# A change to a kernel

A Trainium2 kernel in Tile. Each change is traced through the code before it is run; then its result is given, and at the end why.

## The inputs

From the reference program:

~~~python
D_MODEL = 1024
BATCH = 1
SEQ = 512
DEPTH = 2
HEAD_DIM = 64
ROT_DIM = HEAD_DIM // 4
ROPE_THETA = 500000.0
Q_BLOCK = 128
EPS = 1e-6
NEG = -1e30
PLE_DIM = 256
DA_HEADS = 4
DA_QK = DA_HEADS * 2 * HEAD_DIM
DA_VDIM = 2 * HEAD_DIM
DA_WIDTH = DA_HEADS * DA_VDIM
DSA_HEADS = 8
DSA_WIDTH = DSA_HEADS * HEAD_DIM
IDX_HEADS = 8
IDX_DIM = 64
DSA_TOPK_MAX = 256
NSA_GROUPS = 2
NSA_HPG = 4
NSA_HEADS = NSA_GROUPS * NSA_HPG
NSA_WIDTH = NSA_HEADS * HEAD_DIM
KV_C = NSA_GROUPS * HEAD_DIM
CMP_LEN = 32
CMP_STRIDE = 16
CMP_HIDDEN = 128
SLC_BLOCK = 64
SLC_TOPN_MAX = 16
WINDOW = 512
FORCE_SCORE = 1e4
BRANCH_WIDTH = 512
N_BRANCH = 3
IN_SPLITS = (
    DA_QK, DA_QK, DA_WIDTH, BRANCH_WIDTH,
    DSA_WIDTH, HEAD_DIM, HEAD_DIM, BRANCH_WIDTH,
    IDX_HEADS * IDX_DIM, IDX_DIM, IDX_HEADS,
    NSA_WIDTH, KV_C, KV_C, KV_C, KV_C, KV_C, KV_C,
    BRANCH_WIDTH, NSA_HEADS * 3,
    N_BRANCH * D_MODEL,
)
N_IN = sum(IN_SPLITS)
kernel_name = "hybrid_diff_dsa_nsa_trunk"
def setup_inputs(seed: int = 0) -> dict:
    key = jax.random.key(seed)
    ks = jax.random.split(key, 20)
    def nrm(k, shape, scale):
        return jax.random.normal(k, shape, jnp.float32) * scale
    L, D = DEPTH, D_MODEL
    return {
        "x": nrm(ks[0], (BATCH, SEQ, D), 1.0),
        "p": nrm(ks[1], (DEPTH, BATCH, SEQ, PLE_DIM), 1.0),
        "positions": jnp.broadcast_to(jnp.arange(SEQ, dtype=jnp.int32)[None, :], (BATCH, SEQ)),
        "norm_g": 1.0 + nrm(ks[2], (L, D), 0.02),
        "w_in": nrm(ks[3], (L, D, N_IN), D ** -0.5),
        "diff_lambda": nrm(ks[4], (L, 4, HEAD_DIM), 0.1),
        "diff_subln_g": 1.0 + nrm(ks[5], (L, DA_VDIM), 0.02),
        "cmp_pe_k": nrm(ks[6], (L, CMP_LEN, HEAD_DIM), 0.1),
        "cmp_w1_k": nrm(ks[7], (L, CMP_LEN, HEAD_DIM, CMP_HIDDEN), (CMP_LEN * HEAD_DIM) ** -0.5),
        "cmp_w2_k": nrm(ks[8], (L, CMP_HIDDEN, HEAD_DIM), CMP_HIDDEN ** -0.5),
        "cmp_pe_v": nrm(ks[9], (L, CMP_LEN, HEAD_DIM), 0.1),
        "cmp_w1_v": nrm(ks[10], (L, CMP_LEN, HEAD_DIM, CMP_HIDDEN), (CMP_LEN * HEAD_DIM) ** -0.5),
        "cmp_w2_v": nrm(ks[11], (L, CMP_HIDDEN, HEAD_DIM), CMP_HIDDEN ** -0.5),
        "w_up": nrm(ks[12], (L, N_BRANCH, BRANCH_WIDTH, D), BRANCH_WIDTH ** -0.5),
        "w_out": nrm(ks[13], (L, D, D), D ** -0.5),
        "ple_norm_g": 1.0 + nrm(ks[14], (L, D), 0.02),
        "w_ple": nrm(ks[15], (L, PLE_DIM, D), PLE_DIM ** -0.5),
        "w_ple_gate": nrm(ks[16], (L, D, D), D ** -0.5),
        "final_norm_g": 1.0 + nrm(ks[17], (D,), 0.02),
    }
def setup_inputs(seed=0):
    import zlib
    import numpy as np
    out = dict(_drawn_inputs(seed))
    spreads = {}
    factors = {'norm_g': 3.873,
     'diff_subln_g': 8.0,
     'cmp_pe_k': 8.0,
     'cmp_w1_k': 3.009,
     'cmp_w2_k': 2.949,
     'cmp_pe_v': 5.053,
     'ple_norm_g': 117.28,
     'final_norm_g': 23.841}
    for name, (base, spread) in spreads.items():
        noise = np.random.default_rng([zlib.crc32(name.encode()), seed]).standard_normal(out[name].shape)
        drawn = base * np.exp(spread * noise) if base else spread * noise
        out[name] = __import__('jax').numpy.asarray(drawn.astype(out[name].dtype))
    for name, factor in factors.items():
        out[name] = (out[name] * factor).astype(out[name].dtype)
    return out
~~~

## The kernel

This version passes the check below. Parts that the changes do not touch are left out, as marked.

~~~python
import itertools
import math
import numpy as np
import concourse.bacc as bacc
import concourse.bass as bass
import concourse.tile as tile
from concourse import mybir
from concourse._compat import with_exitstack
from concourse.bass_utils import run_bass_kernel_spmd
F32 = mybir.dt.float32
F32R = mybir.dt.float32r
I32 = mybir.dt.int32
AF = mybir.ActivationFunctionType
ALU = mybir.AluOpType
AX = mybir.AxisListType
L, D, S, P = 2, 1024, 512, 128
KT, NQ = D // P, S // P
EPS = 1e-6
NEG = -1e30
USED = -3e38
NCMP, CW = 31, 32
ROUNDS = 16
NQB = 6
PV_LAG = 3
POOL_OUT = (2, 5)
A_TOPK = (0, 0, 1, 1)
C_TOPK = (0, 0, 1, 1)
NRAW = 4
NWS = 4
LO_V = 4
NKB = 10
THETA = 500000.0
SPLITS = (
    ("a_q", 512), ("a_k", 512), ("a_v", 512), ("a_g", 512),
    ("b_q", 512), ("b_k", 64), ("b_v", 64), ("b_g", 512),
    ("i_q", 512), ("i_k", 64), ("i_w", 8),
    ("c_q", 512), ("c_kc", 128), ("c_vc", 128), ("c_ks", 128), ("c_vs", 128),
    ("c_kw", 128), ("c_vw", 128), ("c_g", 512), ("c_bg", 24), ("merge", 3072),
)
OFF = {}
_o = 0
for _n, _w in SPLITS:
    OFF[_n] = (_o, _w)
    _o += _w
def _cols(name, lo=0, n=None):
    o, w = OFF[name]
    return np.arange(o + lo, o + lo + (w - lo if n is None else n))
CPERM = np.concatenate([np.arange((g * 4 + t) * 64, (g * 4 + t) * 64 + 64) for t in range(4) for g in range(2)])
def _feature_tiles():
    tiles = {}
    for t in range(4):
        tiles["IQ", t] = _cols("i_q", 128 * t, 128)
# ... lines 53 to 68 left out
FT = _feature_tiles()
UNIT = {k: i for i, k in enumerate(FT)}
# ... lines 71 to 78 left out
NU = len(UNIT)
TOKC = np.concatenate([_cols("i_w"), _cols("c_bg"), _cols("b_v"), _cols("c_vs"), _cols("c_vw")])
NTOK = len(TOKC)
SM = {}
# ... lines 83 to 87 left out
NSM = _o
CO = {}
# ... lines 90 to 93 left out
NCO = _o
SWAP = list(range(8, 16)) + list(range(8)) + list(range(16, 32))
def _parts(value, widths):
    out, rest = [], value
    for bits in widths:
        e = math.floor(math.log2(abs(rest)))
        q = 2.0 ** (e - bits + 1)
        part = math.floor(rest / q) * q
        out.append(float(part))
        rest -= part
    out.append(float(np.float32(rest)))
    return out
@with_exitstack
def trunk_kernel(ctx, tc, xT, pT, pos, freq, W, WK, small, con, out):
    nc = tc.nc
    V, G, A, T = nc.vector, nc.gpsimd, nc.scalar, nc.tensor
    PS = bass.MemoryType.PSUM
    Q_LO, ROPE_ADD, BR_LO = G, V, V
    cp = ctx.enter_context(tc.tile_pool(name="cp", bufs=1))
    lp = ctx.enter_context(tc.tile_pool(name="lp", bufs=1))
    bp = ctx.enter_context(tc.tile_pool(name="bp", bufs=8))
    wp = ctx.enter_context(tc.tile_pool(name="wp", bufs=2))
    sp = ctx.enter_context(tc.tile_pool(name="sp", bufs=4))
    pp = ctx.enter_context(tc.tile_pool(name="pp", bufs=3, space=PS))
    dp = ctx.enter_context(tc.tile_pool(name="dp", bufs=1, space=bass.MemoryType.DRAM))
    uid = [0]
    def nm(s):
        uid[0] += 1
        return "%s_%d" % (s, uid[0])
    def sb(tag, shape=(P, S), dt=F32, pool=None, bufs=None):
        return (pool or sp).tile(list(shape), dt, tag=tag, name=nm(tag), bufs=bufs)
    def ps(tag, bufs):
        return pp.tile([P, S], F32, tag=tag, name=nm(tag), bufs=bufs)
    def mm_ps():
        return ps("mm", 3)
    def at_ps():
        return ps("at", 5)
    sc_ps = tr_ps = pv_ps = at_ps
    def tmp(dt=F32):
        return sb("t", dt=dt, bufs=5)
    def f(t):
        return t.bitcast(F32)
    posi = cp.tile([P, NQ], I32, name="posi")
    nc.scalar.dma_start(posi, pos)
    inv = cp.tile([P, 8], F32, name="inv")
    nc.scalar.dma_start(inv, freq)
    consts = cp.tile([P, NCO], F32, name="consts")
    ident = consts[:, CO["ident"][0] : CO["ident"][1]]
    mask = consts[:, CO["mask"][0] : CO["mask"][1]]
    cmask = consts[:, CO["cmask"][0] : CO["cmask"][1]]
    valid = consts[:, CO["valid"][0] : CO["valid"][1]]
    ones = cp.tile([P, P], F32, name="ones")
    V.memset(ones, 1.0)
    def rsqrt(y, v, n):
        h = sb("ni", (P, n), I32, bufs=2)
        t = sb("nt", (P, n), bufs=2)
        V.tensor_scalar(h, v.bitcast(I32), 1, None, ALU.logical_shift_right)
        V.tensor_scalar(y.bitcast(I32), h, -1.0, 1597463007.0, ALU.mult, ALU.add)
        for _ in range(3):
            V.tensor_tensor(t, y, y, ALU.mult)
            V.scalar_tensor_tensor(t, t, -0.5, v, ALU.mult, ALU.mult)
            V.scalar_tensor_tensor(y, t, 1.5, y, ALU.add, ALU.mult)
    def square(sums, x):
        sq = tmp()
        A.activation(sq, x, AF.Square)
        sums["n"] = sums.get("n", 0) + 1
        if 1 < sums["n"] < KT:
            before = sums.get("acc", sums.get("last"))
            if "acc" not in sums:
                sums["acc"] = sb("g", bufs=3)
            V.tensor_tensor(sums["acc"], before, sq, ALU.add)
        sums["last"] = sq
    def rms_stats(sums):
        pst = tr_ps()
        for b in range(NQ):
            c = slice(b * P, (b + 1) * P)
            T.matmul(pst[:, b : b + 1], sums["acc"][:, c], ones[:, 0:1], start=True, stop=False)
            T.matmul(pst[:, b : b + 1], sums["last"][:, c], ones[:, 0:1], start=False, stop=True)
        ms = sb("ms", (P, NQ), bufs=2)
        V.tensor_scalar(ms, pst[:, 0:NQ], 1.0 / D, EPS, ALU.mult, ALU.add)
        rstd = sb("rstd", (P, NQ), bufs=2)
        rsqrt(rstd, ms, NQ)
        prb = tr_ps()
        dg = tmp()
        for b in range(NQ):
            V.tensor_scalar(dg[:, b * P : (b + 1) * P], ident, rstd[:, b : b + 1], None, ALU.mult)
        T.matmul(prb, ones, dg, start=True, stop=True)
        R = sb("R", bufs=1)
        A.copy(R, prb)
        return rstd, R, prb
    lo_turn = [0]
    def load_raw(src):
        raw = sb("raw", (P, S), pool=wp, bufs=NRAW)
        nc.sync.dma_start(raw[:, : src.shape[1]], src)
        return raw
    def weights(src, n):
        his, los = [], []
        step = S // n * n
        for c in range(0, src.shape[1], step):
            w = min(step, src.shape[1] - c)
            raw = load_raw(src[:, c : c + w])
            hi = sb("whi", (P, S), F32R, pool=wp, bufs=NWS)
            lo = sb("wlo", (P, S), F32R, pool=wp, bufs=NWS)
            A.copy(hi[:, :w], raw[:, :w])
            lo_turn[0] += 1
            eng = V if lo_turn[0] % LO_V == 0 else G
            eng.tensor_tensor(lo[:, :w], raw[:, :w], f(hi)[:, :w], ALU.subtract)
            his += [hi[:, k : k + n] for k in range(0, w, n)]
            los += [lo[:, k : k + n] for k in range(0, w, n)]
        return his, los
    posf = cp.tile([P, NQ], F32, name="posf")
    ang = cp.tile([P, NQ, 8], F32, name="ang")
    kk = cp.tile([P, NQ, 8], F32, name="kk")
    MAGIC = 12582912.0
    PI = 3.1415925
    sin8 = cp.tile([P, NQ, 8], F32, name="sin8")
    cos8 = cp.tile([P, NQ, 8], F32, name="cos8")
    nsin8 = cp.tile([P, NQ, 8], F32, name="nsin8")
    A.activation(sin8[:, 0, 0:1], ones[:, 0:1], AF.Sin)
    def angles():
        V.tensor_copy(posf, posi)
        V.tensor_tensor(ang, posf[:, :, None].to_broadcast([P, NQ, 8]),
                        inv[:, None, :].to_broadcast([P, NQ, 8]), ALU.mult)
        for period, widths in ((2 * math.pi * 4096, (7,) * 7), (2 * math.pi, (12, 12))):
            V.tensor_scalar(kk, ang, float(np.float32(1.0 / period)), None, ALU.mult)
            V.tensor_scalar(kk, kk, MAGIC, None, ALU.add)
            V.tensor_scalar(kk, kk, -MAGIC, None, ALU.add)
            for part in _parts(period, widths):
                V.scalar_tensor_tensor(ang, kk, -part, ang, ALU.mult, ALU.add)
        V.tensor_scalar(ang, ang, PI, -PI, ALU.min, ALU.max)
        A.activation(sin8, ang, AF.Sin)
        V.tensor_scalar(kk, ang, -1.0, None, ALU.mult)
        V.tensor_tensor(kk, kk, ang, ALU.max)
        V.tensor_scalar(kk, kk, -1.0, math.pi / 2, ALU.mult, ALU.add)
        A.activation(cos8, kk, AF.Sin)
        V.tensor_scalar(nsin8, sin8, -1.0, None, ALU.mult)
    base = []
    def rope_tables(R):
        scaled = []
        for name, fill, first, second in (("cosb", 1.0, cos8, cos8), ("sinb", 0.0, nsin8, sin8)):
            ex = tmp()
            exv = ex.rearrange("p (b h d) -> p b h d", b=NQ, h=2)
            G.memset(ex, fill)
            for h in range(2):
                V.tensor_copy(exv[:, :, h, 0:8], first)
                V.tensor_copy(exv[:, :, h, 8:16], second)
            pt = tr_ps()
            for b in range(NQ):
                T.transpose(pt[:, b * P : (b + 1) * P], ex[:, b * P : (b + 1) * P], ident)
            tb = tmp()
            A.copy(tb, pt)
            dt = dp.tile([P, S], F32, name=name)
            nc.scalar.dma_start(dt, tb)
            base.append(dt)
            scaled.append(sb(name, bufs=1))
            V.tensor_tensor(scaled[-1], pt, R, ALU.mult)
        return scaled
    sums = {}
    for l in range(L):
        sm = lp.tile([P, NSM], F32, tag="small", name=nm("small"))
        nc.scalar.dma_start(sm, small[l])
        def par(name, a=0, n=None):
            s0, s1 = SM[name]
            return sm[:, s0 + a : (s1 if n is None else s0 + a + n)]
        have = {}
        if l == 0:
            have["w"] = weights(W[l, UNIT["IKBK", 0]], P)
            xs = []
            for d in range(KT):
                t = sb("X", pool=bp)
                nc.sync.dma_start(t, xT[:, d, :])
                xs.append(t)
            nc.scalar.dma_start(consts, con)
            resid = [xT[:, d, :] for d in range(KT)]
        else:
            resid = []
            for d in range(KT):
                t = dp.tile([P, S], F32, name="res%d" % d)
                nc.scalar.dma_start(t, xs[d])
                resid.append(t)
        def scaled_split(xs, gname):
            his, los = [], []
            for d in range(KT):
                hi = sb("HI", dt=F32R, pool=bp)
                lo = sb("LO", dt=F32R, pool=bp)
                g = par(gname, d, 1)
                A.activation(hi, xs[d], AF.Copy, scale=g)
                V.scalar_tensor_tensor(lo, xs[d], g, f(hi), ALU.mult, ALU.subtract)
                his.append(hi)
                los.append(lo)
            return his, los
        HI, LO = scaled_split(xs, "ng")
        if l == 0:
            angles()
        def tok_product(pieces, n, evac, banks):
            banks = [bank() for bank in banks]
            for q in range(4):
                hi, lo = weights(pieces[q], n)
                for b in range(NQ):
                    c = slice(b * P, (b + 1) * P)
                    for k in range(2):
                        kt = 2 * q + k
                        T.matmul(banks[b][:, :n], HI[kt][:, c], hi[k], start=kt == 0, stop=False)
                        T.matmul(banks[b][:, :n], LO[kt][:, c], hi[k], start=False, stop=False)
                        T.matmul(banks[b][:, :n], HI[kt][:, c], lo[k], start=False, stop=kt == KT - 1)
                        yield 3 * n / 2400.0
            for b in range(NQ):
                evac(b, banks[b])
        def statistics():
            if l == 0:
                for t in xs:
                    square(sums, t)
            rstd, R, _ = rms_stats(sums)
            if l == 0:
                Cr, Sr = rope_tables(R)
            else:
                Cr, Sr = sb("cosb", bufs=1), sb("sinb", bufs=1)
                for t, b in ((Cr, base[0]), (Sr, base[1])):
                    nc.scalar.dma_start(t, b)
                    V.tensor_tensor(t, t, R, ALU.mult)
            rhalf = sb("rhalf", (P, NQ), bufs=1)
            V.tensor_scalar(rhalf, rstd, 0.5, None, ALU.mult)
            have.update(rstd=rstd, R=R, Cr=Cr, Sr=Sr, rhalf=rhalf)
        iw = sb("iw", (P, NQ, 8), bufs=1)
        gate = sb("gate", (P, NQ, 24), bufs=1)
        BV = [sb("BV%d" % b, (P, 3, 64), F32R, bufs=1) for b in range(NQ)]
        VS = [sb("VS%d" % b, (P, 4, 64), F32R, bufs=1) for b in range(NQ)]
        VW = [sb("VW%d" % b, (P, 4, 64), F32R, bufs=1) for b in range(NQ)]
        def evac_tok(b, bank):
            r, rhalf = have["rstd"][:, b : b + 1], have["rhalf"]
            V.tensor_scalar(iw[:, b, :], bank[:, 0:8], r, 8.0 ** -0.5 * 64.0 ** -0.5, ALU.mult, ALU.mult)
            A.activation(gate[:, b, :], bank[:, 8:32], AF.Tanh, scale=rhalf[:, b : b + 1])
            A.activation(BV[b][:, 0, :], bank[:, 32:96], AF.Copy, scale=r)
            V.tensor_copy(BV[b][:, 2, :], f(BV[b])[:, 0, :])
            V.scalar_tensor_tensor(BV[b][:, 1, :], bank[:, 32:96], r, f(BV[b])[:, 0, :], ALU.mult, ALU.subtract)
            for dst, c in ((VS[b], 96), (VW[b], 224)):
                src = bank[:, c : c + 128].rearrange("p (g d) -> p g d", g=2)
                A.activation(dst[:, 0:4:3, :], src, AF.Copy, scale=r)
                V.scalar_tensor_tensor(dst[:, 1:3, :], src, r, f(dst)[:, 0:4:3, :], ALU.mult, ALU.subtract)
        def product(dst, wh, wl, xh, xl):
            n = len(wh)
            for k in range(n):
                T.matmul(dst, wh[k], xh[k], start=k == 0, stop=False)
                T.matmul(dst, wh[k], xl[k], start=False, stop=False)
                T.matmul(dst, wl[k], xh[k], start=False, stop=k == n - 1)
                yield 0.65
        def proj(key, xh=None, xl=None):
            hi, lo = have.pop("w", None) or weights(W[l, UNIT[key]], P)
            p = mm_ps()
            yield from product(p, hi, lo, xh or HI, xl or LO)
            return p
        def result(gen):
            while True:
                try:
                    next(gen)
                except StopIteration as e:
                    return e.value
        def rope(p):
            z, sh = tmp(), tmp()
            V.stream_shuffle(sh, p, SWAP)
            V.tensor_tensor(z, p, Cr, ALU.mult)
            G.tensor_tensor(sh, sh, Sr, ALU.mult)
            ROPE_ADD.tensor_tensor(z, z, sh, ALU.add)
            return z
        def split(z, tag, bufs, scale=1.0, eng=V):
            hi, lo = sb(tag, dt=F32R, bufs=bufs), sb(tag, dt=F32R, bufs=bufs)
            if scale == 1.0:
                A.copy(hi, z)
                eng.tensor_tensor(lo, z, f(hi), ALU.subtract)
            else:
                A.activation(hi, z, AF.Copy, scale=scale)
                V.scalar_tensor_tensor(lo, z, scale, f(hi), ALU.mult, ALU.subtract)
            return hi, lo
        def stacks(z):
            e, o = sb("Q", dt=F32R, bufs=NQB), sb("Q", dt=F32R, bufs=NQB)
            A.copy(e[0:64], z[0:64])
            A.copy(o[64:128], z[64:128])
            Q_LO.tensor_tensor(e[64:128], z[0:64], f(e)[0:64], ALU.subtract)
            Q_LO.tensor_tensor(o[0:64], z[64:128], f(o)[64:128], ALU.subtract)
            return e, o
        def dup(z, r, scale):
            h, w = sb("K", dt=F32R, bufs=NKB), sb("K", dt=F32R, bufs=NKB)
            a, b = (slice(0, 64), slice(64, 128)) if r == 0 else (slice(64, 128), slice(0, 64))
            A.activation(h[a], z[a], AF.Copy, scale=scale)
            A.activation(h[b], z[a], AF.Copy, scale=scale)
            V.scalar_tensor_tensor(w[a], z[a], scale, f(h)[a], ALU.mult, ALU.subtract)
            G.tensor_scalar(w[b], f(w)[a], 1.0, 0.0, ALU.mult, ALU.add)
            return h, w
        def qk(dst, q, k, i):
            n = P * (i + 1)
            c = slice(i * P, (i + 1) * P)
            T.matmul(dst[:, :n], q[:, c], k[0][:, :n], start=True, stop=False)
            T.matmul(dst[:, :n], q[:, c], k[1][:, :n], start=False, stop=True)
        POFF = [0, 128, 384, 768]
        QK_US = [0.22, 0.22, 0.33, 0.44]
        TR_US = [0.44, 0.33, 0.22, 0.11]
        def causal(i):
            return mask[:, 384 - i * P : 512]
        def softmax_parts(pt, i, sc, m, st):
            n = P * (i + 1)
            blk = pt[:, POFF[i] : POFF[i] + n]
            mn = sb("mx", (P, 1), bufs=8)
            have["reduced"] = V.tensor_tensor_reduce(blk, sc[:, :n], m, 1.0, -NEG, ALU.add, ALU.min, mn)
            A.activation(blk, blk, AF.Exp, bias=mn, scale=-1.0, accum_out=st[:, i : i + 1])
        def fold(o, pvb, r):
            a, b = (slice(0, 64), slice(64, 128)) if r == 0 else (slice(64, 128), slice(0, 64))
            t = tmp()
            A.copy(t[a], pvb[b])
            V.tensor_tensor(o[a], pvb[a], t[a], ALU.add)
        def branch_tile(o):
            h, w = sb("BRh", dt=F32R, bufs=5), sb("BRl", dt=F32R, bufs=5)
            A.copy(h, o)
            BR_LO.tensor_tensor(w, o, f(h), ALU.subtract)
            return h, w
        first = [result(proj(key)) for key in (("IKBK", 0), ("IQ", 0))]
        statistics()
        rstd, R, Cr, Sr = (have[k] for k in ("rstd", "R", "Cr", "Sr"))
# ... lines 411 to 414 left out
        lsum = sb("lsum", (P, 2), bufs=1)
        V.tensor_reduce(lsum, lpr.rearrange("p (a d) -> p a d", a=2), AX.X, ALU.add)
        A.activation(lsum, lsum, AF.Exp)
        nlam = sb("nlam", (P, 1), bufs=1)
# ... lines 419 to 421 left out
        V.tensor_scalar(sub, par("sub"), 1.0 - lam_init, None, ALU.mult)
        def silu_gate(key):
            p = yield from proj(key)
            z, th = tmp(), tmp()
            V.tensor_tensor(z, p, R, ALU.mult)
            A.activation(th, z, AF.Tanh, scale=0.5)
            g = sb("g", bufs=3)
            V.scalar_tensor_tensor(g, th, 1.0, z, ALU.add, ALU.mult)
            have[key] = g
        def stacked(key):
            p = yield from proj(key)
            have[key] = stacks(rope(p))
        def keys(key, one, two):
            p = yield from proj(key)
            z = rope(p)
            have[one] = dup(z, 0, -0.125)
            have[two] = dup(z, 1, -0.125)
        def c_query(t):
# ... lines 440 to 462 left out
            have["pc", t] = pc
        def compressed(key, pe):
            p = yield from proj((key, 0))
            kv = tmp()
            V.tensor_tensor(kv, p, R, ALU.mult)
            bl = sb("P", (P, 1280), bufs=3)
# ... lines 469 to 477 left out
            have[key, 0] = blv
        def compressed2(key, unit):
            blv = have[key, 0]
            ph = mm_ps()
# ... lines 482 to 499 left out
        def compressed_k():
            hk = have["KC", 1]
            pk = mm_ps()
            T.matmul(pk[:, : 2 * NCMP], par("w2k"), hk[:, : 2 * NCMP], start=True, stop=True)
            KCb = sb("KCb", (P, 64), bufs=1)
            G.memset(KCb, 0.0)
            for g in range(2):
                rows = slice(64 * g, 64 * g + 64)
                V.tensor_copy(KCb[rows, g * CW : g * CW + NCMP], pk[rows, g * NCMP : (g + 1) * NCMP])
            have["KCb"] = KCb
            yield 0.3
# ... lines 511 to 530 left out
        def merge(n, d):
            p = yield from proj(("M%d" % n, d))
            th = tmp()
            V.tensor_tensor(th, p, R, ALU.mult)
            A.activation(th, th, AF.Tanh, scale=0.5)
            if ("raw", d) in have:
                del have["raw", d]
                V.scalar_tensor_tensor(y[d], th, 1.0, y[d], ALU.add, ALU.mult)
            else:
                ths[n, d] = th
# ... lines 541 to 556 left out
        def merge_up(n, d2):
            yield from merge(n, 2 * d2)
            yield from merge(n, 2 * d2 + 1)
            yield from rise(n, d2)
        acc = sb("acc", (P, 1152), bufs=1)
        AOFF = [None, 0, 256, 640]
        def index_scores(t):
            for r in range(2):
                h = 2 * t + r
                for i in range(1, NQ):
# ... lines 567 to 569 left out
                    rl = tmp()
                    A.activation(rl[:, :n], sc[:, :n], AF.Relu)
                    a = acc[:, AOFF[i] : AOFF[i] + n]
                    V.scalar_tensor_tensor(a, rl[:, :n], iw[:, i, h : h + 1], causal(i) if h == 0 else a,
                                           ALU.mult, ALU.subtract if h == 0 else ALU.add)
                    yield QK_US[i]
        selm = [acc[:, AOFF[i] : AOFF[i] + P * (i + 1)] for i in range(1, NQ)]
        def topk():
            for _ in range(ROUNDS):
                for a in selm:
                    m8 = sb("m8", (P, 8), bufs=3)
                    V.max(m8, a)
                    V.match_replace(a, m8, a, USED)
                    yield
            for a in selm:
                V.tensor_scalar(a, a, -2e38, -NEG, ALU.is_gt, ALU.mult)
                yield
        chain = topk()
        def background(n):
            with tc.issue_after(have["reduced"].ins):
                for _ in range(n):
                    next(chain, None)
        tails = []
        def finish():
            for _ in range(len(tails)):
                yield from tails.pop(0)()
        def attend_a(h):
            pts, sts = [], []
            for c in range(2):
                pt = sb("P", (P, 1280), bufs=3)
                st = sb("st", (P, NQ), bufs=4)
                for i in range(NQ):
                    sc = sc_ps()
                    qk(sc, have["AQ", h][c], have["AK", h, c], i)
                    softmax_parts(pt, i, sc, causal(i), st)
                    background(A_TOPK[i])
                    yield QK_US[i]
                pts.append(pt)
                sts.append(st)
                yield from finish()
            rr, cf = sb("rr", (P, 2, NQ), bufs=2), sb("cf", (P, NQ), bufs=2)
# ... lines 611 to 622 left out
                def put():
                    i, at = held.pop(0)
                    for j in range(i + 1):
                        T.matmul(po[:, i * P : (i + 1) * P], at[:, j * P : (j + 1) * P],
                                 AV[j][:, h * P : (h + 1) * P], start=j == 0, stop=j == i)
                    return 0.22 * (i + 1)
# ... lines 629 to 654 left out
                def turn():
                    tr = tr_ps()
                    for i in range(NQ):
                        c = slice(i * P, (i + 1) * P)
                        T.transpose(tr[:, c], on[:, c], ident)
                    V.scalar_tensor_tensor(on, tr, sub, have["AG", h], ALU.mult, ALU.mult)
                    have["BR0", h] = branch_tile(on)
                    yield 0.5
# ... lines 663 to 665 left out
            pt = sb("P", (P, 1280), bufs=3)
# ... lines 667 to 684 left out
            def put():
                j, c, h, w = held.pop(0)
                T.matmul(pvb[:, c], vt[j], h[:, c], start=first and j == 0, stop=False)
                T.matmul(pvb[:, c], vt[j], w[:, c], start=False, stop=last and j == NQ - 1)
                return 2 * TR_US[j]
# ... lines 690 to 703 left out
        def attend(heads, gate_key, br_key):
            o = sb("o", bufs=2)
            flat = []
            for r, (maps, before) in enumerate(heads):
                box = {}
                for m, mp in enumerate(maps):
                    flat.append((r, box, mp, m == 0, m == len(maps) - 1, before))
            def weigh_one(pt, r, box, mp, first, last, before):
                if first:
                    box["pv"] = pv_ps()
                    if before is not None:
                        before(box["pv"])
                yield from weigh(pt, mp[4], box["pv"], first and before is None, last)
                if last:
                    fold(o, box["pv"], r)
            def close():
                G.tensor_tensor(o, o, have[gate_key], ALU.mult)
                have[br_key] = branch_tile(o)
            for r, box, mp, first, last, before in flat:
                pt = yield from softmax(*mp[:4])
                yield from finish()
                def tail(a=(pt, r, box, mp, first, last, before), final=(r == 1 and last)):
                    yield from weigh_one(*a)
                    if final:
                        close()
# ... lines 729 to 732 left out
        def vtile(X, r):
            return [X[j][:, r : r + 2, :].rearrange("p a d -> p (a d)") for j in range(NQ)]
        def attend_b(t):
            heads = [([(have["BQ", t][r], have["BK"], masks_b, None, vtile(BV, r))], None) for r in range(2)]
            yield from attend(heads, ("BG", t), ("BR1", t))
# ... lines 738 to 748 left out
                def before(pvb, g=g):
                    vz = have["VCz"][:, g].rearrange("p a d -> p (a d)")
                    T.matmul(pvb, vz, ch, start=True, stop=False)
# ... lines 752 to 756 left out
        def run(*gens):
            for g in gens:
                for _ in g:
                    pass
        def weave(att, att_us, dense, dense_us):
            gens = [att, itertools.chain(*dense)]
            done, total, live = [0.0, 0.0], [att_us, dense_us], [True, True]
            while any(live):
                k = 0 if live[0] and (not live[1] or done[0] / total[0] <= done[1] / total[1]) else 1
                try:
                    done[k] += next(gens[k])
                except StopIteration:
                    live[k] = False
        U = 5.2
# ... lines 771 to 776 left out
        AV = [sb("X", pool=bp) for _ in range(NQ)]
# ... lines 778 to 793 left out
        def gate_c(t):
            return silu_gate(("CG", t))
        def query_b(t):
            return stacked(("BQ", t))
        def gate_b(t):
            return silu_gate(("BG", t))
# ... lines 800 to 804 left out
        for _ in chain:
# ... lines 806 to 814 left out
        YH, YL = [], []
        for d in range(KT):
            h, w = sb("HI", dt=F32R, pool=bp), sb("LO", dt=F32R, pool=bp)
            A.copy(h, y[d])
            V.tensor_tensor(w, y[d], f(h), ALU.subtract)
            YH.append(h)
            YL.append(w)
        xs, sums = [], {}
        for d in range(KT):
            p = result(proj(("WO", d), YH, YL))
            t = sb("X", pool=bp)
            nc.scalar.dma_start(t, resid[d])
            V.scalar_tensor_tensor(t, p, 0.25, t, ALU.mult, ALU.add)
            xs.append(t)
            square(sums, t)
        PH, PL = [], []
        for k in range(2):
            raw = sb("K", bufs=NKB)
            nc.scalar.dma_start(raw, pT[l, :, k, :])
            h, w = split(raw, "K", NKB)
            PH.append(h)
            PL.append(w)
        ple = []
        for u in range(2):
            hi, lo = weights(W[l, UNIT["PL", u]], P)
            for dd in range(4):
                p = mm_ps()
                run(product(p, hi[2 * dd : 2 * dd + 2], lo[2 * dd : 2 * dd + 2], PH, PL))
                t = sb("Q", bufs=NQB) if len(ple) < NQB else sb("o", bufs=2)
                A.copy(t, p)
                ple.append(t)
        GH, GL = scaled_split(xs, "pg")
        for d in range(KT):
# ... lines 848 to 852 left out
            V.tensor_tensor(th, p, R2, ALU.mult)
            A.activation(th, th, AF.Tanh, scale=0.5)
            V.scalar_tensor_tensor(th, th, 1.0, ple[d], ALU.add, ALU.mult)
            V.scalar_tensor_tensor(xs[d], th, 0.5, xs[d], ALU.mult, ALU.add)
            square(sums, xs[d])
    _, R, prb = rms_stats(sums)
    for d in range(KT):
        if d in POOL_OUT:
            t = sb("K", bufs=NKB)
            A.activation(t, xs[d], AF.Copy, scale=par("fg", d, 1))
            G.tensor_tensor(t, t, R, ALU.mult)
        else:
            t = tmp()
            V.scalar_tensor_tensor(t, xs[d], par("fg", d, 1), prb, ALU.mult, ALU.mult)
        nc.sync.dma_start(out[d], t)
def _tiles(m):
    k, n = m.shape
    return m.reshape(k // P, P, n // P, P).transpose(2, 1, 0, 3).reshape(n // P, P, k)
def _arrange(x, p, positions, norm_g, w_in, diff_lambda, diff_subln_g,
             cmp_pe_k, cmp_w1_k, cmp_w2_k, cmp_pe_v, cmp_w1_v, cmp_w2_v,
             w_up, w_out, ple_norm_g, w_ple, w_ple_gate, final_norm_g):
    W = np.empty((L, NU, P, 1024), np.float32)
    WK = np.empty((L, 4, P, 2 * NTOK), np.float32)
    small = np.empty((L, P, NSM), np.float32)
    for l in range(L):
        for key, c in FT.items():
            W[l, UNIT[key]] = _tiles(w_in[l][:, c])[0]
        av = w_in[l][:, _cols("a_v")].reshape(4, 2, P, 512)
        tk = w_in[l][:, TOKC].reshape(4, 2, P, NTOK)
        for q in range(4):
            W[l, UNIT["AV", q]] = av[q].transpose(1, 0, 2).reshape(P, 1024)
            WK[l, q] = tk[q].transpose(1, 0, 2).reshape(P, 2 * NTOK)
        for n in range(3):
            up = w_up[l, n]
# ... lines 887 to 898 left out
        for nm, w1 in (("C1K", cmp_w1_k), ("C1V", cmp_w1_v)):
# ... lines 900 to 902 left out
        def put(name, v):
            small[l, :, SM[name][0] : SM[name][1]] = v
# ... lines 905 to 913 left out
    con = np.zeros((P, NCO), np.float32)
    q = np.arange(P)[:, None]
    def putc(name, v):
        con[:, CO[name][0] : CO[name][1]] = v
    putc("ident", np.eye(P, dtype=np.float32))
    putc("mask", np.where(np.arange(512)[None, :] - 384 <= q, 0.0, -NEG))
    freq = np.empty((P, 8), np.float32)
# ... lines 921 to 937 left out
def kernel(**inputs):
    arrays = _arrange(**{k: np.asarray(v) for k, v in inputs.items()})
    nc = bacc.Bacc("TRN2", target_bir_lowering=False, num_devices=1)
    aps = [nc.dram_tensor(k, v.shape, mybir.dt.from_np(v.dtype), kind="ExternalInput").ap() for k, v in arrays.items()]
    out = nc.dram_tensor("out", (KT, P, S), F32, kind="ExternalOutput").ap()
    with tile.TileContext(nc) as tc:
        trunk_kernel(tc, *aps, out)
    r = run_bass_kernel_spmd(nc, [arrays], core_ids=[0])
    o = np.asarray(r.results[0]["out"]).reshape(D, S)
    return np.ascontiguousarray(o.T).reshape(1, S, D)
~~~

## The check

Each version is built for the chip and then run in the instruction-level simulator with its race detector on. The run must end, and the outputs must be finite and agree with the reference within bounds. A version can fail by a data race, a semaphore race, a deadlock, NaN or inf, wrong values, a read of memory that it has not written, or a refusal by the build. The simulator fills memory that was never written with NaN and refuses most reads of bytes that still belong to an earlier tile. Tile gives a tile its slot at its first write; tiles of one tag take their slots in the order in which the code first writes them, while other ready work may be reordered; a deadlock over slots is found when the kernel is built.

## Change 1, to the kernel above

~~~diff
--- before.py
+++ after.py
@@ -27,7 +27,6 @@
 C_TOPK = (0, 0, 1, 1)
 NRAW = 4
 NWS = 4
-LO_V = 4
 NKB = 10
 THETA = 500000.0
 SPLITS = (
@@ -103,10 +102,276 @@
         rest -= part
     out.append(float(np.float32(rest)))
     return out
+class View:
+    __slots__ = ("tile", "steps", "cells")
+    def __init__(self, tile, steps, cells):
+        self.tile, self.steps, self.cells = tile, steps, cells
+    @property
+    def shape(self):
+        return self.cells.shape
+    def __getitem__(self, key):
+        return View(self.tile, self.steps + (("getitem", key, None),), self.cells[key])
+    def rearrange(self, pattern, **sizes):
+        return View(self.tile, self.steps + (("rearrange", pattern, sizes),),
+                    _rearranged(self.cells, pattern, sizes))
+    def bitcast(self, dt):
+        return View(self.tile, self.steps + (("bitcast", dt, None),), self.cells)
+    def to_broadcast(self, shape):
+        return View(self.tile, self.steps + (("broadcast", shape, None),), np.broadcast_to(self.cells, shape))
+    def box(self):
+        a, b = int(self.cells[(0,) * self.cells.ndim]), int(self.cells[(-1,) * self.cells.ndim])
+        w = self.tile.width
+        return a // w, b // w, a % w, b % w
+    def columns(self):
+        n = 1
+        for c in self.cells.shape[1:]:
+            n *= c
+        return n
+    def put_down(self):
+        x = self.tile.put_down()
+        for kind, a, b in self.steps:
+            if kind == "getitem":
+                x = x[a]
+            elif kind == "rearrange":
+                x = x.rearrange(a, **b)
+            elif kind == "bitcast":
+                x = x.bitcast(a)
+            else:
+                x = x.to_broadcast(a)
+        return x
+def _axes(text):
+    out, group = [], None
+    for w in text.replace("(", " ( ").replace(")", " ) ").split():
+        if w == "(":
+            group = []
+        elif w == ")":
+            out.append(group)
+            group = None
+        elif group is not None:
+            group.append(w)
+        else:
+            out.append([w])
+    return out
+def _rearranged(cells, pattern, sizes):
+    left, right = [_axes(t) for t in pattern.split("->")]
+    sizes = dict(sizes)
+    flat = []
+    for group, n in zip(left, cells.shape):
+        known = 1
+        for a in group:
+            known *= sizes.get(a, 1)
+        for a in group:
+            if a not in sizes:
+                sizes[a] = n // known
+        flat += group
+    x = cells.reshape([sizes[a] for a in flat])
+    x = x.transpose([flat.index(a) for g in right for a in g])
+    out = []
+    for g in right:
+        n = 1
+        for a in g:
+            n *= sizes[a]
+        out.append(n)
+    return x.reshape(out)
+_CELLS = {}
+class Plan:
+    class Tile:
+        __slots__ = ("pool", "shape", "dt", "name", "ring", "uses", "end", "slot", "real", "width",
+                     "writes", "reads", "space", "users", "filler")
+        def put_down(self):
+            if self.real is None:
+                if self.space == "dram":
+                    self.real = self.pool.tile(list(self.shape), self.dt, name=self.name)
+                else:
+                    self.real = self.pool.tile(list(self.shape), self.dt, tag="%s%d" % (self.ring, self.slot),
+                                               name=self.name, bufs=1)
+            return self.real
+    class Op:
+        __slots__ = ("engines", "call", "args", "kw", "ins", "outs", "us", "after", "left", "next",
+                     "ready", "rank", "tiles", "start", "lag", "engine", "seq")
+    class Engine:
+        def __init__(self, plan, names):
+            self.plan, self.names = plan, names
+        def __getattr__(self, call):
+            return lambda *args, **kw: self.plan.add(self.names, call, args, kw)
+    def __init__(self, tc):
+        self.nc, self.tc = tc.nc, tc
+        self.ops, self.rings, self.size = [], {}, {}
+        self.shift = 0
+        self.sine = None
+    def engine(self, *names):
+        return Plan.Engine(self, names)
+    def tile(self, pool, shape, dt, name, ring, bufs, space="sbuf"):
+        t = Plan.Tile()
+        t.pool, t.shape, t.dt, t.name, t.ring, t.space = pool, tuple(shape), dt, name, ring, space
+        t.uses, t.end, t.slot, t.real, t.users, t.filler = 0, 0.0, None, None, [], None
+        t.writes, t.reads = [], []
+        t.width = 1
+        for c in t.shape[1:]:
+            t.width *= c
+        if space != "dram":
+            self.size[ring] = max(bufs, self.size.get(ring, 0))
+            self.rings.setdefault(ring, []).append(t)
+        if t.shape not in _CELLS:
+            _CELLS[t.shape] = np.arange(t.shape[0] * t.width, dtype=np.int32).reshape(t.shape)
+        return View(t, (), _CELLS[t.shape])
+    def add(self, names, call, args, kw):
+        op = Plan.Op()
+        op.engines, op.call, op.args, op.kw = names, call, args, kw
+        outs = [args[0]]
+        if call == "tensor_tensor_reduce":
+            outs.append(args[-1])
+        if kw.get("accum_out") is not None:
+            outs.append(kw["accum_out"])
+        op.outs = [x for x in outs if isinstance(x, View)]
+        op.ins = [x for x in list(args[1:]) + list(kw.values())
+                  if isinstance(x, View) and not any(x is o for o in outs[1:])]
+        op.seq = len(self.ops)
+        op.rank = op.seq + self.shift
+        op.next, op.ready, op.start = [], 0.0, None
+        op.after = set()
+        op.us, op.lag = self.cost(names[0], op)
+        for x in op.ins:
+            box = x.box()
+            for b, w in x.tile.writes:
+                if self.meet(b, box):
+                    op.after.add(w)
+        for x in op.outs:
+            box, t = x.box(), x.tile
+            for line in (t.writes, t.reads):
+                for b, w in line:
+                    if self.meet(b, box):
+                        op.after.add(w)
+        for x in op.ins:
+            x.tile.reads.append((x.box(), op))
+        for x in op.outs:
+            box, t = x.box(), x.tile
+            t.writes = [(b, w) for b, w in t.writes if not self.within(b, box)] + [(box, op)]
+            t.reads = [(b, w) for b, w in t.reads if not self.within(b, box) or w is op]
+        func = next((a for a in args if isinstance(a, AF)), None)
+        if func == AF.Sin:
+            self.sine = op
+        elif func in (AF.Exp, AF.Tanh) and self.sine is not None:
+            op.after.add(self.sine)
+        if names[0] == "tensor":
+            t = op.outs[0].tile
+            if t.filler is not None:
+                op.after.add(t.filler)
+            t.filler = op
+        op.after.discard(op)
+        op.tiles = {id(x.tile): x.tile for x in op.ins + op.outs}
+        op.left = len(op.after)
+        for t in op.tiles.values():
+            t.uses += 1
+            if t.space != "dram":
+                t.users.append(op)
+                op.left += 1
+        for a in op.after:
+            a.next.append(op)
+        self.ops.append(op)
+        return op
+    @staticmethod
+    def meet(a, b):
+        return a[0] <= b[1] and b[0] <= a[1] and a[2] <= b[3] and b[2] <= a[3]
+    @staticmethod
+    def within(a, b):
+        return b[0] <= a[0] and a[1] <= b[1] and b[2] <= a[2] and a[3] <= b[3]
+    def cost(self, engine, op):
+        if op.call == "dma_start":
+            return 0.65, 2.4
+        n = max(x.columns() for x in op.ins + op.outs)
+        psum = any(x.tile.space == "psum" for x in op.ins + op.outs)
+        if engine == "tensor":
+            if op.call == "transpose":
+                return 0.109, 0.25
+            n = op.outs[0].columns()
+            if op.ins[0].tile.dt == F32R:
+                return max(0.112, 0.0135 + 0.000418 * n), 0.25
+            return 2 * max(0.112, 0.0135 + n / 1200.0), 0.25
+        if engine == "vector":
+            us = 0.15 + n / 960.0
+            if n >= 128 and not psum and len(op.ins) > 1:
+                us *= 1.25
+            if op.call == "tensor_tensor_reduce":
+                us += 0.08
+            if op.call == "match_replace":
+                us += 0.08
+            return us, 0.08
+        if engine == "scalar":
+            if op.call == "copy":
+                us = 0.16 + 0.00084 * n + (0.0 if psum else 0.03)
+            else:
+                us = 0.30 + 0.00080 * n
+            if op.kw.get("accum_out") is not None:
+                us += 0.19
+            return us, 0.08
+        if op.call == "tensor_tensor":
+            return 0.08 + 0.00248 * n, 0.08
+        return 0.1 + 0.00115 * n, 0.08
+    def put_down(self):
+        names = ("tensor", "vector", "scalar", "gpsimd", "sync")
+        free = dict.fromkeys(names, 0.0)
+        can = {e: [] for e in names}
+        slots = {r: [(0.0, k) for k in range(self.size[r])] for r in self.rings}
+        line = {r: list(t) for r, t in self.rings.items()}
+        def enter(op):
+            if op.left == 0:
+                for e in op.engines:
+                    can[e].append(op)
+        def give(ring):
+            while line[ring] and slots[ring]:
+                t = line[ring].pop(0)
+                at, t.slot = min(slots[ring])
+                slots[ring].remove((at, t.slot))
+                for op in t.users:
+                    op.ready = max(op.ready, at)
+                    op.left -= 1
+                    enter(op)
+        for r in line:
+            give(r)
+        done = 0
+        while done < len(self.ops):
+            best = None
+            for e in names:
+                pick = None
+                for op in can[e]:
+                    at = max(free[e], op.ready)
+                    if pick is None or (at, op.rank) < (pick[0], pick[1].rank):
+                        pick = (at, op)
+                if pick and (best is None or pick[0] < best[0]):
+                    best = (pick[0], e, pick[1])
+            if best is None:
+                raise RuntimeError("the plan is stuck")
+            at, e, op = best
+            us, lag = (op.us, op.lag) if e == op.engines[0] else self.cost(e, op)
+            op.engine, op.start = e, at
+            free[e] = at + us
+            for x in op.engines:
+                can[x].remove(op)
+            done += 1
+            end = at + us + lag
+            for o in op.next:
+                o.ready = max(o.ready, at + us if o.engines == (e,) and op.call != "dma_start" else end)
+                o.left -= 1
+                enter(o)
+            for t in op.tiles.values():
+                t.uses -= 1
+                t.end = max(t.end, end)
+                if t.uses == 0 and t.space != "dram":
+                    slots[t.ring].append((t.end, t.slot))
+                    give(t.ring)
+        E = mybir.EngineType
+        with self.tc.manual_schedule(engines={E.PE, E.DVE, E.Activation, E.Pool, E.SP}):
+            for op in sorted(self.ops, key=lambda o: (o.start, o.seq)):
+                real = [a.put_down() if isinstance(a, View) else a for a in op.args]
+                kw = {k: a.put_down() if isinstance(a, View) else a for k, a in op.kw.items()}
+                getattr(getattr(self.nc, op.engine), op.call)(*real, **kw)
 @with_exitstack
 def trunk_kernel(ctx, tc, xT, pT, pos, freq, W, WK, small, con, out):
     nc = tc.nc
-    V, G, A, T = nc.vector, nc.gpsimd, nc.scalar, nc.tensor
+    plan = Plan(tc)
+    V, G, A, T, SY = [plan.engine(e) for e in ("vector", "gpsimd", "scalar", "tensor", "sync")]
+    VG = plan.engine("gpsimd", "vector")
     PS = bass.MemoryType.PSUM
     Q_LO, ROPE_ADD, BR_LO = G, V, V
     cp = ctx.enter_context(tc.tile_pool(name="cp", bufs=1))
@@ -121,9 +386,14 @@
         uid[0] += 1
         return "%s_%d" % (s, uid[0])
     def sb(tag, shape=(P, S), dt=F32, pool=None, bufs=None):
-        return (pool or sp).tile(list(shape), dt, tag=tag, name=nm(tag), bufs=bufs)
+        bufs = bufs or {id(bp): 8, id(wp): 2}.get(id(pool), 4)
+        return plan.tile(pool or sp, shape, dt, nm(tag), tag, bufs)
     def ps(tag, bufs):
-        return pp.tile([P, S], F32, tag=tag, name=nm(tag), bufs=bufs)
+        return plan.tile(pp, (P, S), F32, nm(tag), tag, bufs, "psum")
+    def const(name, shape, dt=F32):
+        return plan.tile(cp, shape, dt, nm(name), name, 1)
+    def dram(name):
+        return plan.tile(dp, (P, S), F32, nm(name), name, 1, "dram")
     def mm_ps():
         return ps("mm", 3)
     def at_ps():
@@ -133,16 +403,16 @@
         return sb("t", dt=dt, bufs=5)
     def f(t):
         return t.bitcast(F32)
-    posi = cp.tile([P, NQ], I32, name="posi")
-    nc.scalar.dma_start(posi, pos)
-    inv = cp.tile([P, 8], F32, name="inv")
-    nc.scalar.dma_start(inv, freq)
-    consts = cp.tile([P, NCO], F32, name="consts")
+    posi = const("posi", [P, NQ], I32)
+    A.dma_start(posi, pos)
+    inv = const("inv", [P, 8], F32)
+    A.dma_start(inv, freq)
+    consts = const("consts", [P, NCO], F32)
     ident = consts[:, CO["ident"][0] : CO["ident"][1]]
     mask = consts[:, CO["mask"][0] : CO["mask"][1]]
     cmask = consts[:, CO["cmask"][0] : CO["cmask"][1]]
     valid = consts[:, CO["valid"][0] : CO["valid"][1]]
-    ones = cp.tile([P, P], F32, name="ones")
+    ones = const("ones", [P, P], F32)
     V.memset(ones, 1.0)
     def rsqrt(y, v, n):
         h = sb("ni", (P, n), I32, bufs=2)
@@ -181,10 +451,9 @@
         R = sb("R", bufs=1)
         A.copy(R, prb)
         return rstd, R, prb
-    lo_turn = [0]
     def load_raw(src):
         raw = sb("raw", (P, S), pool=wp, bufs=NRAW)
-        nc.sync.dma_start(raw[:, : src.shape[1]], src)
+        SY.dma_start(raw[:, : src.shape[1]], src)
         return raw
     def weights(src, n):
         his, los = [], []
@@ -195,20 +464,18 @@
             hi = sb("whi", (P, S), F32R, pool=wp, bufs=NWS)
             lo = sb("wlo", (P, S), F32R, pool=wp, bufs=NWS)
             A.copy(hi[:, :w], raw[:, :w])
-            lo_turn[0] += 1
-            eng = V if lo_turn[0] % LO_V == 0 else G
-            eng.tensor_tensor(lo[:, :w], raw[:, :w], f(hi)[:, :w], ALU.subtract)
+            VG.tensor_tensor(lo[:, :w], raw[:, :w], f(hi)[:, :w], ALU.subtract)
             his += [hi[:, k : k + n] for k in range(0, w, n)]
             los += [lo[:, k : k + n] for k in range(0, w, n)]
         return his, los
-    posf = cp.tile([P, NQ], F32, name="posf")
-    ang = cp.tile([P, NQ, 8], F32, name="ang")
-    kk = cp.tile([P, NQ, 8], F32, name="kk")
+    posf = const("posf", [P, NQ], F32)
+    ang = const("ang", [P, NQ, 8], F32)
+    kk = const("kk", [P, NQ, 8], F32)
     MAGIC = 12582912.0
     PI = 3.1415925
-    sin8 = cp.tile([P, NQ, 8], F32, name="sin8")
-    cos8 = cp.tile([P, NQ, 8], F32, name="cos8")
-    nsin8 = cp.tile([P, NQ, 8], F32, name="nsin8")
+    sin8 = const("sin8", [P, NQ, 8], F32)
+    cos8 = const("cos8", [P, NQ, 8], F32)
+    nsin8 = const("nsin8", [P, NQ, 8], F32)
     A.activation(sin8[:, 0, 0:1], ones[:, 0:1], AF.Sin)
     def angles():
         V.tensor_copy(posf, posi)
@@ -242,16 +509,16 @@
                 T.transpose(pt[:, b * P : (b + 1) * P], ex[:, b * P : (b + 1) * P], ident)
             tb = tmp()
             A.copy(tb, pt)
-            dt = dp.tile([P, S], F32, name=name)
-            nc.scalar.dma_start(dt, tb)
+            dt = dram(name)
+            A.dma_start(dt, tb)
             base.append(dt)
             scaled.append(sb(name, bufs=1))
             V.tensor_tensor(scaled[-1], pt, R, ALU.mult)
         return scaled
     sums = {}
     for l in range(L):
-        sm = lp.tile([P, NSM], F32, tag="small", name=nm("small"))
-        nc.scalar.dma_start(sm, small[l])
+        sm = plan.tile(lp, (P, NSM), F32, nm("small"), "small", 1)
+        A.dma_start(sm, small[l])
         def par(name, a=0, n=None):
             s0, s1 = SM[name]
             return sm[:, s0 + a : (s1 if n is None else s0 + a + n)]
@@ -261,15 +528,15 @@
             xs = []
             for d in range(KT):
                 t = sb("X", pool=bp)
-                nc.sync.dma_start(t, xT[:, d, :])
+                SY.dma_start(t, xT[:, d, :])
                 xs.append(t)
-            nc.scalar.dma_start(consts, con)
+            A.dma_start(consts, con)
             resid = [xT[:, d, :] for d in range(KT)]
         else:
             resid = []
             for d in range(KT):
-                t = dp.tile([P, S], F32, name="res%d" % d)
-                nc.scalar.dma_start(t, xs[d])
+                t = dram("res%d" % d)
+                A.dma_start(t, xs[d])
                 resid.append(t)
         def scaled_split(xs, gname):
             his, los = [], []
@@ -309,7 +576,7 @@
             else:
                 Cr, Sr = sb("cosb", bufs=1), sb("sinb", bufs=1)
                 for t, b in ((Cr, base[0]), (Sr, base[1])):
-                    nc.scalar.dma_start(t, b)
+                    A.dma_start(t, b)
                     V.tensor_tensor(t, t, R, ALU.mult)
             rhalf = sb("rhalf", (P, NQ), bufs=1)
             V.tensor_scalar(rhalf, rstd, 0.5, None, ALU.mult)
@@ -393,7 +660,7 @@
             n = P * (i + 1)
             blk = pt[:, POFF[i] : POFF[i] + n]
             mn = sb("mx", (P, 1), bufs=8)
-            have["reduced"] = V.tensor_tensor_reduce(blk, sc[:, :n], m, 1.0, -NEG, ALU.add, ALU.min, mn)
+            V.tensor_tensor_reduce(blk, sc[:, :n], m, 1.0, -NEG, ALU.add, ALU.min, mn)
             A.activation(blk, blk, AF.Exp, bias=mn, scale=-1.0, accum_out=st[:, i : i + 1])
         def fold(o, pvb, r):
             a, b = (slice(0, 64), slice(64, 128)) if r == 0 else (slice(64, 128), slice(0, 64))
@@ -586,9 +853,10 @@
                 yield
         chain = topk()
         def background(n):
-            with tc.issue_after(have["reduced"].ins):
-                for _ in range(n):
-                    next(chain, None)
+            plan.shift = 400
+            for _ in range(n):
+                next(chain, None)
+            plan.shift = 0
         tails = []
         def finish():
             for _ in range(len(tails)):
@@ -823,14 +1091,14 @@
         for d in range(KT):
             p = result(proj(("WO", d), YH, YL))
             t = sb("X", pool=bp)
-            nc.scalar.dma_start(t, resid[d])
+            A.dma_start(t, resid[d])
             V.scalar_tensor_tensor(t, p, 0.25, t, ALU.mult, ALU.add)
             xs.append(t)
             square(sums, t)
         PH, PL = [], []
         for k in range(2):
             raw = sb("K", bufs=NKB)
-            nc.scalar.dma_start(raw, pT[l, :, k, :])
+            A.dma_start(raw, pT[l, :, k, :])
             h, w = split(raw, "K", NKB)
             PH.append(h)
             PL.append(w)
@@ -864,7 +1132,8 @@
         else:
             t = tmp()
             V.scalar_tensor_tensor(t, xs[d], par("fg", d, 1), prb, ALU.mult, ALU.mult)
-        nc.sync.dma_start(out[d], t)
+        SY.dma_start(out[d], t)
+    plan.put_down()
 def _tiles(m):
     k, n = m.shape
     return m.reshape(k // P, P, n // P, P).transpose(2, 1, 0, 3).reshape(n // P, P, k)
~~~

### Trace

1. The hunks in order.
 - `LO_V` goes.
 - New `View`, `_axes`, `_rearranged`, `_CELLS` and `Plan`: host-side recording, dependency sets, a list scheduler and emission under `manual_schedule`.
 - `V, G, A, T, SY` become recorders; `VG` may land on gpsimd or vector.
 - `sb`, `ps`, `const`, `dram` return Views; real on-chip tiles get tag `ring+slot`, `bufs=1`.
 - All printed `nc.scalar/sync.dma_start` calls become `A`/`SY`; `weights` uses `VG` for `lo`.
 - `softmax_parts` drops `have["reduced"]`; `background` swaps `issue_after` for `plan.shift = 400`.
 - `plan.put_down()` ends the kernel.

2. Names. `LO_V` and `lo_turn` had their uses in `weights`, both replaced. `have["reduced"]` was read in `background`, replaced too. `tc.issue_after` only shaped order; no data went through it. Several bodies (`softmax`, `attend_a`, `weigh`, parts of `c_query`) are left out; whether they allocate through `sb`/`ps` or directly is not visible, though the printed parts around them all use `sb` and the engine letters.

3. Does a View reproduce the access? `posf[:, :, None].to_broadcast([P, NQ, 8])`: the cells become (128,4,1), then (128,4,8); emission replays the same two steps on the real tile. `f(hi)[:, :w]` replays bitcast then getitem, as before. `ex.rearrange("p (b h d) -> p b h d", b=NQ, h=2)`: 512 columns, known 8, so d = 64, shape (128,4,2,64). `"p (g d) -> p g d"` on 128 columns with g=2 gives d=64. Same operands.

4. Is `box()` safe for strided views? It takes the first and last cells. For `dst[:, 0:4:3, :]` of a (128,4,64) tile they are columns 0 and 255: a superset of the cells written. The following write `dst[:, 1:3, :]` has columns 64..191 and reads 0..255, so it meets the activation and waits for it. Could pruning by `within` drop a writer that a later reader needs? A writer is dropped only when the new writer's box contains it, and that new writer already has it in `after`, since `meet` was tested first. A reader that meets the old box meets the larger one as well. Order survives transitively. Reads are pruned on the same terms, and WAR comes from the loop over `(t.writes, t.reads)`.

5. Outputs beyond `args[0]`. `V.tensor_tensor_reduce(blk, sc, m, 1.0, -NEG, ALU.add, ALU.min, mn)`: `args[-1]` is `mn`, recorded as an output and excluded from the inputs by `is`. The Exp takes `bias=mn` from kw as an input and `accum_out` as an output. `V.match_replace(a, m8, a, USED)` has output a, inputs m8 and a. `SY.dma_start(out[d], t)` has no View output, only input t; the DMA cost returns before any indexing of `outs`. `T.matmul` with a False start reads its destination implicitly; the write-after-write edge covers that.

6. PSUM groups. Under the PSUM page of the Trainium skill, `first_mm` clears the bits of the whole bank across the quadrants written, so order within a bank matters. `pst` in `rms_stats`: column 0 start, stop, then column 1 start, and so on; columns 0 and 1 do not meet by box. Could column 1's start slip between column 0's pair? `t.filler` adds the previous PE op on that tile to `after`, so PE order per bank is program order: pairs 0, 1, 2, 3. The same chain holds for `tok_product` (each bank has 24 matmuls, kt 0..7) and for `transpose` into `pt`. One tile per slot tag, with 3 `mm` + 5 `at`, fills the 8 banks exactly as before.

7. Scheduler counts. Take `A.dma_start(posi, pos)`: after empty, one SBUF tile, left = 1; `give("posi")` makes it 0 and enters it once. The `lo` op of `weights`: after holds the raw DMA and the copy, and it uses three tiles, so left is 5; each completion and each slot grant removes one, and it enters both lists at zero and leaves both when picked. DRAM tiles add nothing to `left` and are not in `rings`.

8. Can emission contradict a dependency? `o.ready` is at least `at + us`, and every cost is positive, so a dependent's start is strictly later. A slot goes back at `t.end` when uses reach 0, and new users get `ready >= at`. Sorting by `(start, seq)` is therefore a linear order consistent with data and slots. For slot tag `t0`, the old tile's last use is emitted before the new tile's first write. With manual order on all five engines, slot waits then point backwards only. No cycle comes from this.

9. Could "the plan is stuck" be raised? Slots go in creation order, and a tile with no user would never free its slot. Printed allocations are all used. Creation well before first write is the risk: `o = sb("o", bufs=2)` in `attend` counts from creation. Tile t is created, one softmax runs, then `finish()` closes t-1: two live, which fits. `banks` in `tok_product` makes 4 at once; all are live together anyway before the first evac. `z, sh = tmp(), tmp()` fit in 5. Layer 1's `BV0`, `cosb` and `acc` are created after layer 0's uses were recorded. Where `attend_a` makes `on` and where the `ths` tiles are dropped is left out, so that part stays uncounted.

10. The lowest undone op has all its predecessors done, and the loop picks from any ready op rather than a queue head, so if the live counts fit in program order, the plan finishes.

11. `VG.tensor_tensor(lo, raw, f(hi), subtract)`: all three in SBUF, legal on either engine. gpsimd ops with PSUM: `G` is used on `sh`, `o`, `t`, `w` among others, all SBUF. Activation tables: Exp and Tanh wait on the last Sin, an earlier op, so no cycle.

12. DRAM and tags. `dram` names become `res0_n`, `cosb_n`, unique; the old code also passed only `name=`, with eight `res` tiles live from one variable. The layer-1 load `A.dma_start(t, b)` meets the store's box on that tile and follows it. Tag collisions such as `BV0`+`0` = `BV00` against other rings: none in the printed names. Space: each ring has the same number of slots, each sized to at most the old maximum, so it does not grow.

13. `plan.shift` alters only `rank` for topk ops, while `after` still chains max, match_replace and the final is_gt in order over `acc`; masks read `acc` after that write. Values are unchanged, as elementwise arithmetic and accumulation order are kept.

14. Weighing: no printed line breaks ordering, legality or contents. The riskiest new access is the first write into a reused slot tag under the manual order; `slots[t.ring].append((t.end, t.slot))` only at `t.uses == 0`, together with the sort on start, closes it. The residual doubt is creation-order slots in unseen bodies. Forecast: the version should pass.

Verdict before the run: it passes the check (chance of passing: 77 in 100).

### Result

The version passed the check. It also gave the right result on a Trainium2 chip.

## Why change 1 passed

A near version deadlocked:

~~~text
DeadlockException: Deadlock detected!
Tile K_584_2405 (needed by I-2406, InstActivation from kernel.py::375) is waiting for a slot of tag 'K0' of pool 'sp' (bufs=1); all of that tag's slots are held by K_495_2062.
Tile raw_713_2489 (needed by I-2490, InstDMACopy from kernel.py::375) is waiting for a slot of tag 'raw2' of pool 'wp' (bufs=1); all of that tag's slots are held by raw_636_2288.
If the tiles on a line above must be live at the same time, raise bufs= for their tag or give some of them another tag.
  line 1219, in kernel: with tile.TileContext(nc) as tc:
~~~

From that version to this one (the hunks that bear on the fault; 4 others are left out):

~~~diff
--- before.py
+++ after.py
@@ -247,8 +247,4 @@
         for x in op.outs:
             box, t = x.box(), x.tile
-            if not t.opened:
-                t.opened = True
-                if t.space != "dram":
-                    op.opens.append(t)
             t.writes = [(b, w) for b, w in t.writes if not self.within(b, box)] + [(box, op)]
             t.reads = [(b, w) for b, w in t.reads if not self.within(b, box) or w is op]
@@ -258,9 +254,17 @@
         elif func in (AF.Exp, AF.Tanh) and self.sine is not None:
             op.after.add(self.sine)
+        if names[0] == "tensor":
+            t = op.outs[0].tile
+            if t.filler is not None:
+                op.after.add(t.filler)
+            t.filler = op
         op.after.discard(op)
         op.tiles = {id(x.tile): x.tile for x in op.ins + op.outs}
+        op.left = len(op.after)
         for t in op.tiles.values():
             t.uses += 1
-        op.left = len(op.after)
+            if t.space != "dram":
+                t.users.append(op)
+                op.left += 1
         for a in op.after:
             a.next.append(op)
@@ -311,13 +315,6 @@
         slots = {r: [(0.0, k) for k in range(self.size[r])] for r in self.rings}
         line = {r: list(t) for r, t in self.rings.items()}
-        opener = {}
-        for op in self.ops:
-            for t in op.opens:
-                opener[id(t)] = op
-        given = set()
-        entered = set()
         def enter(op):
-            if op.left == 0 and op.seq not in entered and all(id(t) in given for t in op.opens):
-                entered.add(op.seq)
+            if op.left == 0:
                 for e in op.engines:
                     can[e].append(op)
@@ -325,16 +322,12 @@
             while line[ring] and slots[ring]:
                 t = line[ring].pop(0)
-                at, k = min(slots[ring])
-                slots[ring].remove((at, k))
-                t.slot = k
-                given.add(id(t))
-                op = opener.get(id(t))
-                if op is not None:
+                at, t.slot = min(slots[ring])
+                slots[ring].remove((at, t.slot))
+                for op in t.users:
                     op.ready = max(op.ready, at)
+                    op.left -= 1
                     enter(op)
         for r in line:
             give(r)
-        for op in self.ops:
-            enter(op)
         done = 0
         while done < len(self.ops):
~~~

The weakest place is the slot hand-over in `Plan.put_down`. `dup` fills one K tile by two activations on disjoint halves, `h[a]` then `h[b]`. Both read only `z[a]`, so the `meet` test gives the second no edge to the first.

In this version every operation on an on-chip tile is counted: `t.users.append(op)` and `op.left += 1`. `give` then runs `for op in t.users:`, raising `op.ready` and lowering `op.left`. Neither half can start before the slot's last use has ended, and sorting by `(o.start, o.seq)` keeps that in the emitted order.

The near version held back only the opener, the first operation to write the tile. The `h[b]` activation could be planned before the grant and so be emitted ahead of the old tile's last use. Its message fits: K_584_2405, needed by I-2406, an InstActivation, waits for 'K0', held by K_495_2062. The message names no source operation, so `dup` is the likely pair. The wait of raw_713 for 'raw2' is likely a knock-on, since a raw tile has one writer.

The rule on waiting comes from the message and the given behaviour of Tile; the missing edge comes from the code. `dup` also stood in the kernel before the change, where no `manual_schedule` fixed an order ahead of the slots.

The trace in hindsight. Step 8 decided it, with "new users get `ready >= at`"; step 7's count of left = 5 (two predecessors, three tiles) is right and includes the slot grants. Neither step asked about a second, independent writer.

Step 14 is false where it says the append at `t.uses == 0`, "together with the sort on start, closes it". Neither line is in the printed hunks, which are the ones that bear on the fault, so both are taken to have stood in the version that deadlocked; what closes it is the count `op.left += 1` for every user, released in `for op in t.users:`.

Step 6 rightly found the `filler` chain for PSUM groups. A version lacking only that was not run.

Steps 2 and 9 left unseen bodies open. The pass settles that the plan was not stuck there and that no slot deadlock arose; the correct chip result was reported separately.

To carry over. When a change fixes instruction order and assigns slots itself, check that every operation on a tile, not just its first writer, waits for the slot grant, especially where two writers fill disjoint parts.
